# A change to a kernel

A Trainium2 kernel in raw Bass. Each change is traced through the code before it is run; then its result is given, and at the end why.

## The inputs

From the reference program:

~~~python
D_MODEL = 1024
BATCH = 1
SEQ = 256
DEPTH = 1
HEAD_DIM = 64
BRANCH_WIDTH = D_MODEL // 2
N_BRANCHES = 4
N_HEADS = BRANCH_WIDTH // HEAD_DIM
SSM_HEADS = N_HEADS
SSM_GROUPS = 2
SSM_STATE = 128
SSM_CONV = 4
SSM_CHUNK = 256
SSM_BC = SSM_GROUPS * SSM_STATE
SSM_CONV_DIM = BRANCH_WIDTH + 2 * SSM_BC
MOBA_BLOCK = 256
MOBA_TOPK = 3
MOBA_Q_CHUNK = 64
FOX_Q_BLOCK = 128
SWA_WINDOW = 128
SWA_KV_HEADS = 2
REL_BUCKETS = 32
REL_MAX_EXACT = REL_BUCKETS // 2
REL_MAX_DISTANCE = 1024
N_BIAS_HEADS = 2 * N_HEADS
D_FF = 256 * math.ceil(8 * D_MODEL / 3 / 256)
NORM_EPS = 1e-6
SPLIT_SIZES = (
    BRANCH_WIDTH,
    SSM_CONV_DIM,
    SSM_HEADS,
    3 * BRANCH_WIDTH,
    3 * BRANCH_WIDTH,
    N_HEADS,
    BRANCH_WIDTH,
    2 * SWA_KV_HEADS * HEAD_DIM,
    N_BRANCHES * D_MODEL,
)
D_IN_PROJ = sum(SPLIT_SIZES)
SPLIT_POINTS = [int(v) for v in np.cumsum(SPLIT_SIZES)[:-1]]
CHUNK = 64
Q_BLOCK = 128
N_MIX_HEADS = D_MODEL // HEAD_DIM
RWKV_DECAY_LORA = 64
def setup_inputs(seed=0):
    out = dict(first_inputs(seed))
    for name, value in second_inputs(seed + 1).items():
        if name != "x":
            out[name + "_2"] = value
    return out
def setup_inputs(seed=0):
    import zlib
    import numpy as np
    out = dict(_drawn_inputs(seed))
    spreads = {}
    factors = {'conv_b': 3.3,
     'sinks': 2.795,
     'rwkv_w2_2': 6.622,
     'rwkv_a0_2': 4.159,
     'rwkv_k_k_2': 118.866,
     'rwkv_k_a_2': 3.15,
     'rwkv_gn_g_2': 15.496,
     'rwkv_gn_b_2': 39.949,
     'mla_q_norm_g_2': 8.0,
     'mla_kv_norm_g_2': 8.0,
     'mla_q_qk_g_2': 8.0,
     'mla_k_qk_g_2': 8.0,
     'gdn_o_norm_g_2': 13.124,
     'ln_ffn_g_2': 3.564,
     'rwkv_r_k_2': 4.069}
    for name, (base, spread) in spreads.items():
        noise = np.random.default_rng([zlib.crc32(name.encode()), seed]).standard_normal(out[name].shape)
        drawn = base * np.exp(spread * noise) if base else spread * noise
        out[name] = jnp.asarray(drawn.astype(out[name].dtype))
    for name, factor in factors.items():
        out[name] = (out[name] * factor).astype(out[name].dtype)
    return out
~~~

## The kernel

This version passes the check below. Parts that the changes do not touch are left out, as marked.

~~~python
from contextlib import ExitStack
import concourse.bass as bass
from concourse import mybir
F32 = mybir.dt.float32
F32R = mybir.dt.float32r
I32 = mybir.dt.int32
ALU = mybir.AluOpType
ACT = mybir.ActivationFunctionType
AX_X = mybir.AxisListType.X
P = 128
S = 256
TT = S // P
D = 1024
KD = D // P
HD = 64
NH = 8
# ... lines 17 to 21 left out
FF1_CHUNKS, FF1_KT = 11, 22
FF2_CHUNKS, FF2_KT = 8, 32
# ... lines 24 to 27 left out
CHUNKS = [("in1", i, w) for i, w in enumerate([KD * 384] + [KD * 512] * 10)]
# ... lines 29 to 31 left out
CHUNKS += [("ffn1", i, KD * 512) for i in range(FF1_CHUNKS)]
# ... lines 33 to 35 left out
CHUNKS += [("ffn2", i, KD * 512) for i in range(FF2_CHUNKS)]
CHUNKS += [("down2", i, 4 * D) for i in range(FF2_KT // 4)]
CHUNK_AT = {(n, i): k for k, (n, i, _) in enumerate(CHUNKS)}
# ... lines 39 to 53 stand in the diff
PIECE = 2048
PIECES = [(n, i, j) for n, i, w in CHUNKS if n in SPLIT or (n == "in2" and i < SPLIT_IN2)
          for j in range(-(-w // PIECE))]
_first = PIECES.index(("out2", 0, 0))
PIECES[_first:_first + 4] = [("out2", i, j) for j in range(2) for i in range(2)]
PIECE_AT = {p: k for k, p in enumerate(PIECES)}
GATE_PIECE = 2 * 512
GATE_PIECES = [(i, j) for i in range(8) for j in range(4)]
BIAS_LOADS = [(0, 8, 0, 0), (8, 2, 0, 20), (12, 2, 2, 20), (10, 2, 4, 24), (14, 2, 6, 24)]
# ... lines 63 to 70 left out
def columns(table):
    at, out = 0, {}
# ... lines 73 to 94 left out
def ring(names, banks, start=0):
    return [(name, banks[(start + k) % len(banks)]) for k, name in enumerate(names)]
HIGH = [4, 5, 6, 7]
ALL8 = [4, 5, 6, 7, 0, 1, 2, 3]
FILLS = norm_fills(0) + [(("table",), 3)]
# ... lines 100 to 107 left out
HALVES = [(0, 1), (2, 3), (4, 5)]
BY_B, BY_K = [[(kind, g) for both in HALVES for g in both] for kind in ("by_b", "by_k")]
# ... lines 110 to 120 left out
GATE_FILL = {"rw": ("gate", 1), "gd": ("gate", 2)}
GATE_BANK = JOB_AT["in2", 6, 0] % 4
# ... lines 123 to 126 left out
        out += [(fam, "t" if lv < LEVELS - 1 else "tt", lv, g) for g in range(3)] + AFTER.get((fam, lv), [])
    return out
POST = [("du", 0), ("gst",), ("gr1", 0), ("gr1", 1), ("du", 1), ("o", 0), ("o", 1), ("o_ss",),
# ... lines 130 to 138 stand in the diff
FILLS += norm_fills(3) + [(("down2", b), 4 + b) for b in range(4)]
FILL_AT = {name: k for k, (name, _) in enumerate(FILLS)}
FILL_USES = []
_seen = [0] * 8
for _name, _b in FILLS:
    FILL_USES.append(_seen[_b])
    _seen[_b] += 1
def build(nc, x, weights, params, params2, consts, tables, rel_bias, norm_final, positions, table_dram, out):
    with ExitStack() as ctx:
# ... lines 148 to 150 left out
        def sem(name):
            if name not in sems:
                sems[name] = ctx.enter_context(nc.semaphore(name))
            return sems[name]
# ... lines 155 to 163 left out
        STAT = sb("STAT", [P, 64])
# ... lines 165 to 182 left out
        OVER_BOTH = over("OVER_BOTH", "HN", 0, [2, KD, S])
        OVER_HN, OVER_HT = OVER_BOTH[:, 0, :, :], OVER_BOTH[:, 1, :, :]
        MIX_LOW = over("MIX_LOW", "ARENA", 17408, [KD, S])
        FIRST_HIGH, FIRST_LOW = over("FIRST_HIGH", "BIAS", 0, [KD, S]), over("FIRST_LOW", "BIAS", KD * S, [KD, S])
# ... lines 187 to 201 left out
        def area(at, *shape):
            n = 1
            for v in shape:
                n *= v
            a = ARENA[:, at:at + n]
            if len(shape) == 2:
                a = a.rearrange("p (a b) -> p a b", a=shape[0])
            return a
# ... lines 210 to 216 left out
        def level_mask(lv, n=4):
            at = (0, P + HD, 2 * P + HD, 3 * P + HD, 4 * P + HD, 6 * P)[lv]
# ... lines 219 to 226 left out
        ident = cst("ident")
        ones = cst("ones")
        GT = area(0, TT, 4 * D)
        SG = area(5632, 2, 512)
        HF1 = area(6656, 2, 512)
        TANH1, RMS_ROW = area(7680, 2, 512), area(8704, S)
# ... lines 233 to 237 left out
        YB = [HN[:, 0, :].rearrange("p (t w) -> p t w", t=TT)] + [area(17920 + 1024 * i, 4, S) for i in range(3)]
# ... lines 239 to 242 left out
        XDT = area(21760, TT, BW)
# ... lines 244 to 262 left out
        STRICT = {"rw": area(15872, NM, P), "gd": area(8192, NM, P)}
# ... lines 264 to 291 left out
        YM = NF[:, 0:512].rearrange("p (t w) -> p t w", t=TT)
        Y_RW = P2[:, Y_RW_AT:Y_RW_AT + 3 * S].rearrange("p (t w) -> p t w", t=3)
        Y_MLA = NF[:, 0:512].rearrange("p (t w) -> p t w", t=2)
# ... lines 295 to 301 stand in the diff
        def job_bank(job):
            return BK[JOB_AT[job] % 4]
        def fill_arrived(eng, name):
            eng.wait_ge(sem("fills_written"), FILL_AT[name] + 1)
            return bank_of(name)
        def fill_out(ins, name):
            ins.then_inc(sem(f"fill_out{FILLS[FILL_AT[name]][1]}"), 1)
        def wait_fill_out(eng, name):
            f = FILL_AT[name]
            eng.wait_ge(sem(f"fill_out{FILLS[f][1]}"), FILL_USES[f] + 1)
        def job_arrived(eng, job):
            eng.wait_ge(sem("jobs_written"), JOB_AT[job] + 1)
            return job_bank(job)
        def job_out(ins, job):
            ins.then_inc(sem(f"job_out{JOB_AT[job] % 4}"), 1)
        def wait_job_out(eng, job):
            j = JOB_AT[job]
            eng.wait_ge(sem(f"job_out{j % 4}"), j // 4 + 1)
# ... lines 320 to 342 left out
        FIRST_HIDDEN = [(kind, 0, j) for kind in ("ffn1", "ffn2") for j in range(2)]
        def like_source(part, k):
            return part.rearrange("p k (t n) -> p k t n", t=2) if PIECES[k] in FIRST_HIDDEN else part
        CONV_SPLITS = {2: 5, 4: 6, 5: 7, 7: 8}
        def wait_piece_used(eng, k):
# ... lines 348 to 356 stand in the diff
            elif kind in ("out1", "out2"):
                eng.wait_ge(sem("jobs_written"), JOB_AT[kind, i, 1] + 1)
            elif PIECES[k + 1:k + 2] and PIECES[k + 1][0] == kind:
# ... lines 360 to 368 left out
        def wait_gate_piece_used(eng, p):
            i, j = GATE_PIECES[p]
            if j == 3:
                eng.wait_ge(sem("jobs_written"), JOB_AT["gate", i, 1] + 1)
# ... lines 373 to 386 left out
        def _(sp):
            for k, (kind, i, width) in enumerate(CHUNKS):
                if k >= NRING:
# ... lines 390 to 392 left out
                    elif (was, n, 0) in PIECE_AT:
                        sp.wait_ge(sem("pieces_split"), max(PIECE_AT[p] for p in PIECES if p[:2] == (was, n)) + 1)
                    else:
                        sp.wait_ge(sem("jobs_written"), max(JOB_AT[j] for j in JOBS if j[:2] == (was, n)) + 1)
# ... lines 397 to 429 left out
        SUMSQ, MEANSQ, RMS, RSTD = [STAT[:, 2 * i:2 * i + 2] for i in range(4)]
# ... lines 431 to 450 left out
        def _(pe):
            state = {"fill": 0, "job": 0, "operand": None}
            def wait_operand(k):
                if state["operand"] is not None:
                    if k % 2 == 0 and state["operand"][0] == "norm":
                        pe.wait_ge(sem("operand_low"), 4 * state["operand"][1] + k // 2 + 1)
                    else:
                        wait_fill_out(pe, (*state["operand"], k // 2))
                    if k == KD - 1:
                        state["operand"] = None
            def open_fill(name):
                f = state["fill"]
                assert FILLS[f][0] == name, (FILLS[f], name)
                b = FILLS[f][1]
                if FILL_USES[f]:
                    pe.wait_ge(sem(f"fill_out{b}"), FILL_USES[f])
                return BK[b]
# ... lines 468 to 473 left out
            def close_fill(ins):
                state["fill"] += 1
                ins.then_inc(sem("fills_written"), 1)
            def open_job(job):
                j = state["job"]
                assert JOBS[j] == job, (JOBS[j], job)
                if j >= 4:
                    pe.wait_ge(sem(f"job_out{j % 4}"), j // 4)
                return BK[j % 4]
            def close_job(ins):
                state["job"] += 1
                ins.then_inc(sem("jobs_written"), 1)
# ... lines 486 to 494 left out
            def keep_running(n):
                j = state["job"]
                if j >= 4:
                    pe.wait_ge(sem(f"job_out{j % 4}"), j // 4)
# ... lines 499 to 519 left out
            def split_piece(kind, i, j):
                k = PIECE_AT[kind, i, j]
                pe.wait_ge(sem("pieces_split"), k + 1)
                return piece_parts(k)
            def product3(o, left, right, first=True, last=True, at=0):
                n = len(left[0])
                for k in range(n):
                    wait_operand(at + k)
                    for a, b in ((0, 0), (0, 1), (1, 0)):
                        ins = pe.matmul(o, left[a][k], right[b][k], start=(first and k == 0 and a + b == 0),
                                        stop=(last and k == n - 1 and a == 1))
                return ins
# ... lines 532 to 539 left out
            def f_jobs_split(kind, i, high=OVER_HT, low=OVER_HN):
                for j in range(2):
                    f_job_split(kind, i, j, high, low)
# ... lines 543 to 548 left out
            def x_transposes(kind, norm, dc):
                for tt in range(TT):
                    wait_job_out(pe, (kind, dc, tt))
                for b in (2 * dc, 2 * dc + 1):
                    o = open_fill(("norm", norm, b))
                    for j in range(2):
                        for tt in range(TT):
                            k = 2 * b + j
# ... lines 557 to 566 stand in the diff
                    high, low = [part[:, k, t * P:(t + 1) * P] for part in w]
                    pe.matmul(o[:, :].rearrange("p (q n) -> p q n", q=2), high, OVER_BOTH[:, :, k, :], start=(k == 0), stop=False,
# ... lines 569 to 607 stand in the diff
                    if j == 0:
                        o = open_job((kind, i, tt))
                        state["job"] += 1
                    else:
                        o = job_bank((kind, i, tt))
# ... lines 613 to 637 left out
            first = (FIRST_HIGH, FIRST_LOW)
# ... lines 639 to 680 left out
            pe.wait_ge(sem("conv_done"), 8)
# ... lines 682 to 805 left out
            def branch_T():
                pe.wait_ge(sem("ya_ready"), 2)
                for tt in range(TT):
                    wait_job_out(pe, ("gate", 6, tt))
# ... lines 810 to 861 left out
            def down(kind, high, low, nk, ready, fills):
                o = [bank_of((fills, b)) for b in range(4)]
                for b in range(4):
                    f = FILL_AT[fills, b]
                    pe.wait_ge(sem(f"fill_out{FILLS[f][1]}"), FILL_USES[f])
                def part(c, k, b):
                    t, (tt, dc) = 2 * c + k, divmod(b, 2)
                    w = split_piece(kind, c // 2, c % 2)
                    return product3(o[b][:, :], [[part[:, t, tt * P:(tt + 1) * P]] for part in (high, low)],
                                    [[part[:, k, dc * 512:(dc + 1) * 512]] for part in w],
                                    first=(t == 0), last=(t == nk - 1))
# ... lines 873 to 887 left out
            state["operand"] = ("mix_T",)
            t_half("out1", 0, 0, OVER_HT, MIX_LOW, between=last_mix_transposes)
            t_half("out1", 0, 1, OVER_HT, MIX_LOW)
# ... lines 891 to 906 stand in the diff
            w = split_piece("in2", 0, 0)
            o = open_job(("in2", 0, 0))
            for t in range(2):
                ins = product3(o[:, t * S:(t + 1) * S], [[part[:, k, t * P:(t + 1) * P] for k in range(KD)] for part in w],
                               [[part[:, k, :] for k in range(KD)] for part in stream2])
            close_job(ins)
            w = split_piece("in2", 0, 1)
# ... lines 914 to 1020 left out
            def spread_rows(names, rows):
                banks = open_halves(*names)
                for t in range(3):
                    for c, o in enumerate(banks):
                        half = slice(c * HD, (c + 1) * HD)
# ... lines 1026 to 1239 left out
            def inverse(fam, part, after=None):
# ... lines 1241 to 1258 left out
                gate = GATE_FILL[fam]
                wait_fill_out(pe, ("gate", gate[1] - 1))
                gate_out, first, second = bank_of(gate)[:, 0:S], 2, 2 if fam == "rw" else 5
# ... lines 1262 to 1296 left out
            for b in range(4):
                if b != GATE_BANK:
                    pe.wait_ge(sem(f"fill_out{b}"), sum(bank == b for _, bank in FILLS))
# ... lines 1300 to 1343 left out
                out2(0, tt, (4,))
            for tt in range(TT):
                out2(0, tt, range(5, KD))
# ... lines 1347 to 1357 stand in the diff
            if n < 8:
                return [prm("conv_w", 8 * tap + n) for tap in range(4)], prm("conv_b", n)
            return [prm2("g_conv", 9 * tap + n - 8) for tap in range(4)], 0.0
# ... lines 1361 to 1374 left out
        def _(act):
# ... lines 1376 to 1380 left out
            act.dma_start(RELB[:, :], rel_bias).then_inc(sem("tables_in"), 16)
            def root(n, src, dst, ready, done):
                act.wait_ge(sem(ready), n)
# ... lines 1384 to 1389 stand in the diff
                    if n >= 3:
                        act.wait_ge(sem("half_sums"), 4 + n - 2)
                    wait_fill_out(act, ("down1", 2 * tt + dc))
                    junk = JUNK2[n % 3]
                else:
                    wait_job_out(act, ("out1" if m == 1 else "out2", dc, tt))
# ... lines 1396 to 1414 left out
            def scale_second(m):
                act.wait_ge(sem("token_scales"), 2 * TOKEN_NORMS[m] + 2)
                src, scale = (HN, TWO_SCALES[:, 1, 1:2]) if m == 2 else (X, RSTD[:, 1:2])
                act.activation(HN[:, 1, 512:D], src[:, 1, 512:D], ACT.Copy, scale=scale).then_inc(sem("hn1_second"), 1)
            def split_high(k):
                if k >= len(PIECES):
                    return
                kind, i, _ = PIECES[k]
                slot, turn = weight_slots(kind, i)
                if PIECES[k] == ("in1", 1, 0):
                    act.wait_ge(sem("second_weights_in"), 16)
                else:
                    act.wait_ge(sem(f"weights_in{slot}"), 16 * turn)
                if PIECES[k] == ("in2", 0, 0):
                    act.wait_ge(sem("hidden_split"), FF1_CHUNKS)
                elif PIECES[k] == ("in2", 0, 1):
                    fill_arrived(act, ("down1", 3))
                elif PIECES[k][0:2] in (("down1", 5), ("down2", 7)):
# ... lines 1433 to 1440 stand in the diff
                    wait_piece_used(act, k - 2)
                act.activation(like_source(piece_parts(k)[0], k), piece_source(k), ACT.Copy).then_inc(sem("pieces_high"), 1)
            def norm_gains(n, banks=range(4)):
                gain = [prm("norm_mix", 0, 8), prm("norm_ffn", 0, 8), prm("ln_mix", 0, 8), prm("ln_ffn", 0, 8)][n]
                high = (FIRST_HIGH, OVER_HT, IN2_HIGH, OVER_HT)[n]
                for b in banks:
                    o = fill_arrived(act, ("norm", n, b))
# ... lines 1448 to 1461 left out
            def gate_high(p):
# ... lines 1463 to 1469 left out
                act.activation(high, src, ACT.Copy).then_inc(sem("gate_high"), 1)
            def conv_tap(n, release=True):
                job, half, _ = conv_tile(n)
# ... lines 1473 to 1477 left out
                    act.wait_ge(sem("conv_done"), n - 1)
# ... lines 1479 to 1483 left out
                ins.then_inc(sem("conv_tap"), 1)
                if (half or job == ("in2", 6, 0)) and release:
                    act.wait_ge(sem("conv_tap"), n + 1)
                    act.sem_inc(sem(f"job_out{JOB_AT[job] % 4}"), 1)
            def conv_tanh(n):
                act.wait_ge(sem("conv_sum"), n + 1)
                act.activation(TH[:, n % 2, :], ACC[:, n % 2, :], ACT.Tanh).then_inc(sem("conv_tanh"), 1)
# ... lines 1491 to 1519 left out
            act.sem_inc(sem("pieces_high"), 1)
# ... lines 1521 to 1542 left out
            for tt in range(TT):
                o = job_arrived(act, ("in1", 10, tt))
                act.activation(SILZ[:, tt, :], o[:, :], ACT.Tanh, scale=0.5).then_inc(sem("z_tanh"), 1)
# ... lines 1546 to 1565 left out
            def take_probs_T(u):
# ... lines 1567 to 1571 left out
                act.activation(PT_[:, u % 2, :], probsT_bank(u)[:, 0:384], ACT.Copy).then_inc(sem("probsT_by_act"), 1)
# ... lines 1573 to 1599 left out
            def y_high(i):
# ... lines 1601 to 1614 left out
                act.activation(flat(YT_HIGH[i % 2]), flat(YB[i]), ACT.Copy).then_inc(sem("y_high"), 1)
# ... lines 1616 to 1636 left out
            out1 = PIECE_AT["out1", 0, 0]
# ... lines 1638 to 1642 left out
            split_high(out1 + 4)
            norm_gains(1, (0, 1))
            split_high(out1 + 5)
            norm_gains(1, (2, 3))
            for tt in range(TT):
# ... lines 1648 to 1664 stand in the diff
                split_high(k)
            for tt in range(TT):
                for dc in range(2):
# ... lines 1668 to 1672 left out
            for k in range(KD):
                wait_fill_out(act, ("norm", 2, k // 2))
# ... lines 1675 to 1687 left out
            act.activation(levels[HD:P, 0:5, 0:HD], levels[HD:P, 0:5, HD:P], ACT.Copy).then_inc(sem("selectors_by_act"), 1)
# ... lines 1689 to 1724 left out
            act.activation(LO[:, 1, :], LO[:, 1, :], ACT.Tanh, scale=0.5).then_inc(sem("lora_by_act"), 1)
# ... lines 1726 to 1751 left out
            act.activation(BETA, BETA, ACT.Tanh, scale=0.5).then_inc(sem("beta_tanh"), 1)
# ... lines 1753 to 1787 left out
            act.wait_ge(sem("conv_done"), 14)
            for src, dst in zip((GQ, GK), GSQ):
                act.activation(dst[:, :, :], src[:, :, :], ACT.Square).then_inc(sem("gdn_squares"), 1)
# ... lines 1791 to 1797 left out
            def gate_tanh(n):
                o = fill_arrived(act, ("gate", n))
                act.activation(GGT[:, n, :], o[:, 0:S], ACT.Tanh, scale=0.5).then_inc(sem("gg_tanh"), 1)
            for g in range(6):
# ... lines 1802 to 1804 left out
                act.activation(STRICT["rw"][:, 2 * g:2 * g + 2, :], o[:, :, 1, :], ACT.Copy).then_inc(sem("strict_by_act"), 1)
# ... lines 1806 to 1810 left out
            def inverse(fam, part, after=None):
# ... lines 1812 to 1823 left out
                act.activation(VD[fam][HD:P, :, :], UM[fam][HD:P, :, :], ACT.Copy).then_inc(sem("halves_by_act"), 1)
# ... lines 1825 to 1830 left out
            def rwkv_between(lv):
# ... lines 1832 to 1834 left out
                elif lv == 5:
# ... lines 1836 to 1840 left out
                    for q in range(2):
                        half = slice(q * HD, (q + 1) * HD)
# ... lines 1843 to 1849 left out
            def delta_between(lv):
                if lv == 2:
                    take_fill(("sa", 1), SA[:, 1, :], 384)
                elif lv == 4:
                    act.activation(OVER_HN[:, 3:5, :], Y_MLA, ACT.Copy).then_inc(sem("y2_high"), 1)
            def delta_after(lv):
# ... lines 1856 to 1864 left out
                elif lv == 5:
                    act.wait_ge(sem("y2_ready"), 1)
                    act.activation(OVER_HN[:, 0:3, :], Y_RW, ACT.Copy).then_inc(sem("y2_high"), 1)
# ... lines 1868 to 1881 left out
            for c in range(2):
                wait_fill_out(act, ("o_r", c))
                act.activation(token_half(OVER_HN[:, 5:8, :], c), token_half(Y_GD, c), ACT.Copy).then_inc(sem("y2_high"), 1)
# ... lines 1885 to 1890 left out
            for tt in range(TT):
                half_squares(4, tt, 1)
            def hidden2_high(q):
# ... lines 1894 to 1909 stand in the diff
        @block.vector
        def _(dve):
            steps = [0]
            def link(ins):
                steps[0] += 1
                ins.then_inc(sem("dve_steps"), 1)
                dve.wait_ge(sem("dve_steps"), steps[0])
            def bc(ap, shape):
                return ap.to_broadcast(shape)
# ... lines 1919 to 1947 left out
            def split_low(k):
                if k >= len(PIECES):
                    return
                dve.wait_ge(sem("pieces_high"), k + 1)
                high, low = [like_source(part, k) for part in piece_parts(k)]
                dve.tensor_tensor(low, piece_source(k), high.bitcast(F32), ALU.subtract)\
                    .then_inc(sem("pieces_split"), 1)
# ... lines 1955 to 1982 left out
            def conv_taps(n):
                job, half, _ = conv_tile(n)
# ... lines 1985 to 1987 left out
                dve.wait_ge(sem("conv_tap"), n + 1)
# ... lines 1989 to 2000 left out
                                         op0=ALU.add, op1=ALU.mult).then_inc(sem("conv_done"), 1)
# ... lines 2002 to 2064 left out
            for tt in range(TT):
                o = fill_arrived(dve, ("xs_T", tt))
                src = o[:, :].rearrange("p (h w) -> p h w", h=NH)
                dst = [t[:, tt, :].rearrange("p (h w) -> p h w", h=NH) for t in (XDT, YB[0])]
# ... lines 2069 to 2209 left out
            for i in range(4):
                for j in range(4):
# ... lines 2212 to 2216 left out
                    if (i, j) == (3, 1):
                        split_low(PIECE_AT["out1", 0, 0])
                    if (i, j) == (3, 2):
                        mix_low((0, 1))
                if i < 2:
# ... lines 2222 to 2227 stand in the diff
            def add_out(kind, dc, tt, scale):
                o = job_arrived(dve, (kind, dc, tt))
                job_out(add_to_x(o, tt, dc, scale), (kind, dc, tt))
            split_low(PIECE_AT["out1", 1, 0])
            for tt in range(TT):
                add_out("out1", 0, tt, 0.5)
            split_low(PIECE_AT["out1", 1, 1])
# ... lines 2235 to 2243 left out
            link(dve.reciprocal(RSTD, RMS))
            dve.tensor_scalar(HALF_RSTD, RSTD, 0.5, None, ALU.mult).then_inc(sem("rms_ready"), 1)
            def hidden_low(high, low, tiles, src, n):
                dve.wait_ge(sem("hidden_high"), n + 1)
                dve.tensor_tensor(flat(low[:, tiles, :]), src, flat(high[:, tiles, :]).bitcast(F32), ALU.subtract)\
# ... lines 2249 to 2274 stand in the diff
                split_low(k)
            dve.wait_ge(sem("late_in"), 32)
            for b in range(4):
                tt, dc = divmod(b, 2)
                cols = slice(dc * 512, (dc + 1) * 512)
# ... lines 2280 to 2315 left out
            def squares(m, dst, name):
                dve.tensor_tensor(dst[:, :, :], m[:, :, :], m[:, :, :], ALU.mult).then_inc(sem(name), 1)
            def means(names, dst, scale, eps, done):
# ... lines 2319 to 2323 left out
                dve.sem_inc(sem(done), 1)
# ... lines 2325 to 2330 left out
            dve.sem_inc(sem("latent_means"), 1)
# ... lines 2332 to 2375 left out
            dve.sem_inc(sem("mla_qk_ready"), 1)
# ... lines 2377 to 2485 left out
                fill_out(dve.scalar_tensor_tensor(out=m, in0=m, scalar=1.0, in1=bank_of(("gate", n))[:, 0:S],
                                                  op0=ALU.add, op1=ALU.mult), ("gate", n))
            eyes = bc(EYES.unsqueeze(1), [P, 4, HD])
            dve.wait_ge(sem("selectors_by_act"), 1)
            at = prm2("levels", P, 4 * P).rearrange("p (l w) -> p l w", l=4)
            dve.transpose(at[:, :, HD:P], at[:, :, 0:HD]).then_inc(sem("masks_turned"), 1)
            fill_arrived(dve, ("v_T", 1))
            for q in range(2):
                half = slice(q * HD, (q + 1) * HD)
                ins = dve.tensor_copy(EYES[half], negident[half, half])
            link(ins)
            def start_inverse(fam, g):
                um, tm = UM[fam][:, 4 * g:4 * g + 4, :], TMC[:, 4 * g:4 * g + 4, :]
                at = STRICT[fam][:, 4 * g:4 * g + 4, 0:HD]
# ... lines 2500 to 2637 left out
            wait_fill_out(dve, ("g_ss",))
# ... lines 2639 to 2655 left out
            wait_fill_out(dve, ("gate", 2))
# ... lines 2657 to 2670 left out
            for c in range(2):
                dve.wait_ge(sem("y2_high"), 3 + c)
                dve.tensor_tensor(token_half(OVER_HT[:, 5:8, :], c), token_half(Y_GD, c),
                                  token_half(OVER_HN[:, 5:8, :], c).bitcast(F32), ALU.subtract).then_inc(sem("y2_split"), 1)
# ... lines 2675 to 2684 left out
            dve.wait_ge(sem("half_sums"), 16)
            link(dve.tensor_tensor(SUMSQ, HALF_SUMS[:, 0, :, 0], HALF_SUMS[:, 0, :, 1], ALU.add))
            link(dve.tensor_scalar(SUMSQ, SUMSQ, 1.0 / D, EPS, ALU.mult, ALU.add))
# ... lines 2688 to 2708 stand in the diff
            for b in range(3):
                o = fill_arrived(dve, ("down2", b))
                fill_out(add_to_x(o, b // 2, b % 2, RSTD[:, b // 2:b // 2 + 1]), ("down2", b))
            o = fill_arrived(dve, ("down2", 3))
            for j in range(2):
                xs = X[:, 1, 512 + j * S:512 + (j + 1) * S]
                ins = dve.scalar_tensor_tensor(out=xs, in0=o[:, j * S:(j + 1) * S], scalar=RSTD[:, 1:2], in1=xs,
# ... lines 2716 to 2721 left out
        def _(pool):
# ... lines 2723 to 2732 left out
            pool.dma_start(table_dram, PT_[0:2 * NH, 0, :].unsqueeze(1).to_broadcast([2 * NH, P, 384])).then_inc(sem("table_stored"), 16)
            pool.wait_ge(sem("table_stored"), 16)
            def load_bias(n):
                row, heads, at, used = BIAS_LOADS[n]
# ... lines 2737 to 2740 left out
                pool.dma_start(HEAD_BIAS[:, at:at + heads, :], diagonal).then_inc(sem(f"bias_in{n}"), 16)
# ... lines 2742 to 2776 left out
            last = prm2("levels", 6 * P, HD)
            pool.memset(last, 0.0).then_inc(sem("masks_by_pool"), 1)
            for n, q in enumerate((0, HD)):
                pool.wait_ge(sem("masks_by_pool"), n + 1)
                pool.memset(last[q:q + 32, 32:HD], 1.0).then_inc(sem("masks_by_pool"), 1)
# ... lines 2782 to 2813 left out
            for g in range(3):
                pool.wait_ge(sem("inverse_started"), 3 + g + 1)
                at = strict[:, 4 * g:4 * g + 4, 0:HD]
                pool.tensor_tensor(at, at, CORNERS[:, 4 * g:4 * g + 4, :], ALU.mult).then_inc(sem("decayed_by_pool"), 1)
# ... lines 2818 to 2845 left out
        "gate": lambda i: k_tiles(splits["gate"][:, i * 512:(i + 1) * 512]),
        "branch": lambda i: k_tiles(a["w_branch"][0, i]),
        "out1": lambda i: k_tiles(a["w_out"][0][:, i * 512:(i + 1) * 512]),
        "ffn1": lambda i: k_tiles(np.concatenate([fg[:, i * 256:(i + 1) * 256], fu[:, i * 256:(i + 1) * 256]], axis=1)),
        "down1": lambda i: k_tiles(a["w_ffn_down"][0][i * 512:(i + 1) * 512]),
        "in2": lambda i: k_tiles(in2[i]),
        "out2": lambda i: k_tiles(a["w_out_2"][0][:, i * 512:(i + 1) * 512]),
        "ffn2": lambda i: k_tiles(a["w_ff1_2"][0][:, i * 512:(i + 1) * 512]),
# ... lines 2854 to 2860 left out
    def rows(v, at=0):
# ... lines 2862 to 2901 left out
    after = np.where(key >= t, 0.0, NEG)
# ... lines 2903 to 2922 left out
~~~

## The check

Each version is built for the chip and then run in the instruction-level simulator with its race detector on. The run must end, and the outputs must be finite and agree with the reference within bounds. A version can fail by a data race, a semaphore race, a deadlock, NaN or inf, wrong values, a read of memory that it has not written, or a refusal by the build. The simulator fills memory that was never written with NaN and refuses most reads of bytes that still belong to an earlier tile. The race detector takes semaphore waits and drains, with what follows from them, as order. Queue order serves between TensorE's matmuls and transposes, except in the row-tile case below; on another engine it does not order a compute instruction's write after an earlier compute instruction's read, whatever the distance. It also counts as data races, when nothing orders them, two engines on one PSUM bank and 32-partition quadrant, reads included; two matmuls from different row tiles of one tiling mode into one bank and quadrant; and two Pool instructions in which different Q7 cores both read or both write the same 16 partitions, the cores being counted from each operand's start partition. A wait on an engine's compute instruction covers its earlier compute instructions. Most reads of SBUF or PSUM bytes last written under another tensor's name are refused, padding included.

## Change 1, to the kernel above

~~~diff
--- before.py
+++ after.py
@@ -39,15 +39,16 @@
 OFFSET = [0]
 for _n, _i, _w in CHUNKS:
     OFFSET.append(OFFSET[-1] + P * _w)
+def tiles_of(chunks):
+    return [(0, j, t) for t in range(2) for j in range(2)] + [(i, j, t) for i in range(1, chunks) for j in range(2) for t in range(2)]
 JOBS = [("in1", i, j) for i in range(11) for j in range(2)]
 JOBS += [("gate", i, j) for i in range(8) for j in range(2)]
 JOBS += [("branch", i, j) for i in range(4) for j in range(4)]
 JOBS += [("out1", i, j) for i in range(2) for j in range(2)]
-JOBS += [("ffn1", i, j) for i in range(FF1_CHUNKS) for j in range(2)]
+JOBS += [("ffn1", i, j, t) for i, j, t in tiles_of(FF1_CHUNKS)]
 JOBS += [("in2", i, j) for i in range(7) for j in range({3: 3, 6: 1}.get(i, 2))]
 JOBS += [("out2", i, j) for i in range(2) for j in range(2)]
-WIDE = [(0, j, t) for t in range(2) for j in range(2)] + [(i, j, t) for i in range(1, FF2_CHUNKS) for j in range(2) for t in range(2)]
-JOBS += [("ffn2", i, j, t) for i, j, t in WIDE]
+JOBS += [("ffn2", i, j, t) for i, j, t in tiles_of(FF2_CHUNKS)]
 JOB_AT = {j: k for k, j in enumerate(JOBS)}
 SPLIT_IN2 = 3
 SPLIT = ("in1", "branch", "out1", "ffn1", "down1", "out2", "ffn2", "down2")
@@ -130,9 +131,9 @@
         ("o_r", 0), ("o_r", 1)]
 FILLS += [(("kk_r", 0), 5), (("kk_r", 1), 6), (("bonus", 0), 7), (("bonus", 1), 4),
           (("b_T",), 6), (("k_T",), 7), (("v_T", 0), 4), (("v_T", 1), 6)]
-FILLS += list(zip(BY_B, (7, 4, 3, 0, 6, 7))) + [(("g_ss",), 5), (("gate", 0), GATE_BANK), (("yM_T",), 4)]
+FILLS += list(zip(BY_B, (7, 4, 1, 2, 6, 7))) + [(("g_ss",), 5), (("gate", 0), GATE_BANK), (("yM_T",), 4)]
 _lists = [BY_K + inverse_fills("rw"), [("sa", 0)] + inverse_fills("gd")]
-_banks = ring(_lists[0] + _lists[1], [3, 0, 5, 6, 7, 4, 2])
+_banks = ring(_lists[0] + _lists[1], [1, 2, 5, 6, 7, 4, 0])
 FILLS += _banks[:len(_lists[0])] + [(GATE_FILL["rw"], GATE_BANK)]
 FILLS += _banks[len(_lists[0]):] + [(GATE_FILL["gd"], GATE_BANK)]
 FILLS += ring(POST, HIGH)
@@ -295,7 +296,8 @@
         Y_GD = HT[:, 5:8, :]
         def y2_low(k):
             return Y_RW_LOW[:, k, :] if k < 3 else Y_MLA_LOW[:, k - 3, :] if k < 5 else OVER_HT[:, k, :]
-        HF2, CROSS = area(24576, 2, 512), area(25600, 2, S)
+        HF2 = area(24576, 2, 512)
+        CROSS = {"ffn1": area(8960, 2, S), "ffn2": area(25600, 2, S)}
         BK = [ctx.enter_context(nc.psum_tensor(f"bank{i}", [P, 512], F32)) for i in range(8)]
         def bank_of(name):
             return BK[FILLS[FILL_AT[name]][1]]
@@ -348,9 +350,9 @@
             kind, i, j = PIECES[k]
             if (kind, i) in TOKEN_CHUNKS and j == 0:
                 eng.wait_ge(sem("first_halves"), TOKEN_CHUNKS.index((kind, i)) + 1)
-            elif kind == "ffn2":
+            elif kind in ("ffn1", "ffn2"):
                 eng.wait_ge(sem("jobs_written"), JOB_AT[kind, i, j, 1] + 1 if i else JOB_AT[kind, 0, 1, j] + 1)
-            elif kind in ("ffn1", "in1", "in2"):
+            elif kind in ("in1", "in2"):
                 eng.wait_ge(sem("jobs_written"), JOB_AT[kind, i, j] + 1)
             elif kind == "branch":
                 eng.wait_ge(sem("jobs_written"), JOB_AT[kind, i, 2 * j + 1] + 1)
@@ -557,10 +559,6 @@
                             ins = pe.transpose(o[:, j * S + tt * P:j * S + (tt + 1) * P],
                                                X[:, tt, k * P:(k + 1) * P], ident)
                     close_fill(ins)
-            def hidden_tile(o, n, w, t, ks):
-                return product3(o[:, n * S:(n + 1) * S], [[part[:, k, t * P:(t + 1) * P] for k in ks] for part in w],
-                                [[part[:, k, :] for k in ks] for part in (OVER_HT, OVER_HN)],
-                                first=(ks[0] == 0), last=(ks[-1] == KD - 1), at=ks[0])
             def wide_tile(o, w, t, ks):
                 for k in ks:
                     wait_operand(k)
@@ -569,39 +567,30 @@
                               skip_group_check=True)
                     ins = pe.matmul(o[:, 0:S], low, OVER_HT[:, k, :], start=False, stop=(k == KD - 1), skip_group_check=True)
                 return ins
-            def wide_start(norm, between):
+            def wide_start(kind, norm, between, factors=None):
                 state["operand"] = ("norm", norm)
                 lower, upper = range(4), range(4, KD)
-                w = split_piece("ffn2", 0, 0)
-                a = open_job(("ffn2", 0, 0, 0))
+                w = split_piece(kind, 0, 0)
+                a = open_job((kind, 0, 0, 0))
                 wide_tile(a, w, 0, lower)
                 x_transposes(*between)
                 state["job"] += 1
-                b = open_job(("ffn2", 0, 1, 0))
+                b = open_job((kind, 0, 1, 0))
                 state["job"] -= 1
                 wide_tile(b, w, 1, lower)
                 close_job(wide_tile(a, w, 0, upper))
                 close_job(wide_tile(b, w, 1, upper))
-                w = split_piece("ffn2", 0, 1)
+                w = split_piece(kind, 0, 1)
                 for j in range(2):
-                    o = open_job(("ffn2", 0, j, 1))
+                    if j and factors:
+                        factors()
+                    o = open_job((kind, 0, j, 1))
                     close_job(wide_tile(o, w, j, range(KD)))
-            def hidden_start(kind, norm, between):
-                state["operand"] = ("norm", norm)
-                lower, upper = range(4), range(4, KD)
-                w = split_piece(kind, 0, 0)
-                a = open_job((kind, 0, 0))
-                hidden_tile(a, 0, w, 0, lower)
-                x_transposes(*between)
-                state["job"] += 1
-                b = open_job((kind, 0, 1))
-                state["job"] -= 1
-                hidden_tile(b, 0, w, 1, lower)
-                hidden_tile(a, 0, w, 0, upper)
-                hidden_tile(b, 0, w, 1, upper).then_inc(sem("first_hidden_read"), 1)
-                w = split_piece(kind, 0, 1)
-                close_job(hidden_tile(a, 1, w, 0, range(KD)))
-                return b, w
+            def wide_rest(kind, chunks):
+                for i, j, t in tiles_of(chunks)[4:]:
+                    w = split_piece(kind, i, j)
+                    o = open_job((kind, i, j, t))
+                    close_job(wide_tile(o, w, t, range(KD)))
             def t_half(kind, i, j, high, low, ready=None, between=None):
                 w = split_piece(kind, i, j)
                 for tt in range(TT):
@@ -891,16 +880,15 @@
             t_half("out1", 1, 0, OVER_HT, MIX_LOW)
             x_transposes("out1", 1, 0)
             t_half("out1", 1, 1, OVER_HT, MIX_LOW)
-            b, w = hidden_start("ffn1", 1, ("out1", 1, 1))
-            pe.wait_ge(sem("rms_ready"), 1)
-            o = open_fill(("rms_row",))
-            for tt in range(TT):
-                ins = pe.matmul(o[:, tt * P:(tt + 1) * P], RSTD[:, tt:tt + 1].to_broadcast([P, P]), ident,
-                                start=True, stop=True)
-            close_fill(ins)
-            close_job(hidden_tile(b, 1, w, 1, range(KD)))
-            for i in range(1, FF1_CHUNKS):
-                f_jobs_split("ffn1", i)
+            def rms_row():
+                pe.wait_ge(sem("rms_ready"), 1)
+                o = open_fill(("rms_row",))
+                for tt in range(TT):
+                    ins = pe.matmul(o[:, tt * P:(tt + 1) * P], RSTD[:, tt:tt + 1].to_broadcast([P, P]), ident,
+                                    start=True, stop=True)
+                close_fill(ins)
+            wide_start("ffn1", 1, ("out1", 1, 1), rms_row)
+            wide_rest("ffn1", FF1_CHUNKS)
             down("down1", HID1_HIGH, HID1_LOW, FF1_KT, lambda t: pe.wait_ge(sem("hidden_split"), t // 2 + 1), "down1")
             norm_transposes(2, (4, 3, 2))
             stream2 = (IN2_HIGH, IN2_LOW)
@@ -1347,11 +1335,8 @@
             out2(1, 0, range(4, KD))
             x_transposes("out2", 3, 0)
             out2(1, 1, range(4, KD))
-            wide_start(3, ("out2", 3, 1))
-            for i, j, t in WIDE[4:]:
-                w = split_piece("ffn2", i, j)
-                o = open_job(("ffn2", i, j, t))
-                close_job(wide_tile(o, w, t, range(KD)))
+            wide_start("ffn2", 3, ("out2", 3, 1))
+            wide_rest("ffn2", FF2_CHUNKS)
             down("down2", HID2_HIGH, HID2_LOW, FF2_KT,
                  lambda t: pe.wait_ge(sem("hidden_split"), FF1_CHUNKS + t // 2 + 1), "down2")
         def conv_weights(n):
@@ -1384,6 +1369,11 @@
                 act.activation(dst, src, ACT.Sqrt).then_inc(sem(done), 1)
             def warm_root():
                 act.activation(SPARE, SMALL[0], ACT.Sqrt)
+            def cross_out(kind, n, tile):
+                o = job_arrived(act, (kind, *tile))
+                if n >= 2:
+                    wait_job_out(act, (kind, *tiles_of({"ffn1": FF1_CHUNKS, "ffn2": FF2_CHUNKS}[kind])[n - 2]))
+                act.activation(CROSS[kind][:, n % 2, :], o[:, 0:S], ACT.Copy).then_inc(sem("cross_by_act"), 1)
             def half_squares(m, tt, dc):
                 n = 2 * (2 * tt + dc)
                 if m == 2:
@@ -1433,8 +1423,6 @@
                     wait_piece_used(act, k - (3 if PIECES[k] in OWN_PARTS else 2))
                 elif kind == "ffn2" and PIECES[k] in FIRST_HIDDEN:
                     wait_piece_used(act, PIECE_AT["out2", 1, 0])
-                elif PIECES[k] == ("ffn1", 1, 0):
-                    act.wait_ge(sem("first_hidden_read"), 1)
                 elif PIECES[k] == ("in1", 2, 0):
                     wait_piece_used(act, PIECE_AT["in1", 0, 0])
                 elif k >= 2 and kind != "out2" and PIECES[k] != ("in1", 1, 0):
@@ -1648,17 +1636,20 @@
                 half_squares(1, tt, 1)
             act.wait_ge(sem("rms_sums"), 1)
             act.activation(RMS, SUMSQ, ACT.Sqrt, bias=SMALL[0], scale=1.0 / D).then_inc(sem("rms_root"), 1)
-            for c in range(FF1_CHUNKS):
-                k = PIECE_AT["ffn1", c, 0]
-                split_high(k + 2)
-                wait_job_out(act, ("ffn1", c, 0))
-                if c >= 2:
-                    wait_job_out(act, ("ffn1", c - 2, 1))
-                act.activation(TANH1[:, c % 2, :], SG[:, c % 2, :], ACT.Tanh, scale=0.5).then_inc(sem("ffn_tanh"), 1)
-                split_high(k + 3)
+            def hidden1_high(c):
                 act.wait_ge(sem("hidden_ready"), c + 1)
                 act.activation(flat(HID1_HIGH[:, 2 * c:2 * c + 2, :]), HF1[:, c % 2, :], ACT.Copy)\
                     .then_inc(sem("hidden_high"), 1)
+            for n, (c, j, t) in enumerate(tiles_of(FF1_CHUNKS)):
+                cross_out("ffn1", n, (c, j, t))
+                if n % 2:
+                    split_high(PIECE_AT["ffn1", 0, 0] + n // 2 + 2)
+                if (j, t) == (0, 1):
+                    act.wait_ge(sem("gates_scaled"), c + 1)
+                    act.activation(TANH1[:, c % 2, :], SG[:, c % 2, :], ACT.Tanh, scale=0.5).then_inc(sem("ffn_tanh"), 1)
+                if c and (j, t) == (0, 0):
+                    hidden1_high(c - 1)
+            hidden1_high(c)
             in2 = PIECE_AT["in2", 0, 0]
             warm_root()
             for k in range(PIECE_AT["down1", 0, 0] + 2, in2 + 1):
@@ -1894,16 +1885,15 @@
                 act.wait_ge(sem("hidden_ready"), FF1_CHUNKS + q + 1)
                 act.activation(flat(HID2_HIGH[:, 2 * q:2 * q + 2, :]), HF2[:, q % 2, :], ACT.Copy)\
                     .then_inc(sem("hidden_high"), 1)
-            for n, (c, j, t) in enumerate(WIDE):
+            for n, (c, j, t) in enumerate(tiles_of(FF2_CHUNKS)):
                 q = 2 * c + j
-                if n % 2 == 0:
+                cross_out("ffn2", n, (c, j, t))
+                if n % 2:
                     split_high(PIECE_AT["ffn2", 0, 0] + n // 2 + 2)
-                o = job_arrived(act, ("ffn2", c, j, t))
-                if n >= 2:
-                    wait_job_out(act, ("ffn2", *WIDE[n - 2]))
-                act.activation(CROSS[:, n % 2, :], o[:, 0:S], ACT.Copy).then_inc(sem("cross_by_act"), 1)
-                if q and t:
+                if q and t == 0 and c:
                     hidden2_high(q - 1)
+                if q == 1 and t:
+                    hidden2_high(0)
             hidden2_high(q)
             for k in range(PIECE_AT["down2", 0, 0] + 2, len(PIECES)):
                 split_high(k)
@@ -2222,6 +2212,11 @@
                     y_low(i + 2)
             split_low(PIECE_AT["out1", 0, 1])
             mix_low((2, 3))
+            def add_cross(kind, n, tile, dst):
+                crossed = 4 * FF1_CHUNKS if kind == "ffn2" else 0
+                dve.wait_ge(sem("cross_by_act"), crossed + n + 1)
+                o, half = job_bank((kind, *tile)), slice(tile[2] * S, (tile[2] + 1) * S)
+                job_out(dve.tensor_tensor(dst[:, half], o[:, S:2 * S], CROSS[kind][:, n % 2, :], ALU.add), (kind, *tile))
             def add_to_x(o, tt, dc, scale):
                 xs = X[:, tt, dc * 512:(dc + 1) * 512]
                 return dve.scalar_tensor_tensor(out=xs, in0=o[:, :], scalar=scale, in1=xs, op0=ALU.mult, op1=ALU.add)
@@ -2249,26 +2244,29 @@
                     .then_inc(sem("hidden_split"), 1)
             def hidden1_low(c):
                 hidden_low(HID1_HIGH, HID1_LOW, slice(2 * c, 2 * c + 2), HF1[:, c % 2, :], c)
-            for c in range(FF1_CHUNKS):
-                split_low(PIECE_AT["ffn1", c, 0] + 2)
-                if c == 0:
-                    o = fill_arrived(dve, ("rms_row",))
-                    fill_out(dve.tensor_copy(RMS_ROW, o[:, 0:S]), ("rms_row",))
-                    wait_fill_out(dve, ("rms_row",))
-                sg = SG[:, c % 2, :]
-                o = job_arrived(dve, ("ffn1", c, 0))
-                job_out(dve.tensor_tensor(sg.rearrange("p (t w) -> p t w", t=2), o[:, :].rearrange("p (t w) -> p t w", t=2),
-                                          bc(RMS_ROW.unsqueeze(1), [P, 2, S]), ALU.mult), ("ffn1", c, 0))
-                if c:
+            for n, (c, j, t) in enumerate(tiles_of(FF1_CHUNKS)):
+                sg, hidden = SG[:, c % 2, :], HF1[:, c % 2, :]
+                if c >= 2 and t == 0:
+                    dve.wait_ge(sem("hidden_split" if j else "hidden_ready"), c - 1)
+                add_cross("ffn1", n, (c, j, t), hidden if j else sg)
+                if (j, t) == (0, 1):
+                    if c == 0:
+                        o = fill_arrived(dve, ("rms_row",))
+                        fill_out(dve.tensor_copy(RMS_ROW, o[:, 0:S]), ("rms_row",))
+                        wait_fill_out(dve, ("rms_row",))
+                    wait_job_out(dve, ("ffn1", c, 0, 1))
+                    tiles = sg.rearrange("p (t w) -> p t w", t=2)
+                    dve.tensor_tensor(tiles, tiles, bc(RMS_ROW.unsqueeze(1), [P, 2, S]), ALU.mult).then_inc(sem("gates_scaled"), 1)
+                elif (j, t) == (1, 1):
+                    dve.wait_ge(sem("ffn_tanh"), c + 1)
+                    link(dve.scalar_tensor_tensor(out=sg, in0=TANH1[:, c % 2, :], scalar=1.0, in1=sg,
+                                                  op0=ALU.add, op1=ALU.mult))
+                    wait_job_out(dve, ("ffn1", c, 1, 1))
+                    dve.tensor_tensor(hidden, hidden, sg, ALU.mult).then_inc(sem("hidden_ready"), 1)
+                if n % 2:
+                    split_low(PIECE_AT["ffn1", 0, 0] + n // 2 + 2)
+                if c and (j, t) == (0, 0):
                     hidden1_low(c - 1)
-                dve.wait_ge(sem("ffn_tanh"), c + 1)
-                link(dve.scalar_tensor_tensor(out=sg, in0=TANH1[:, c % 2, :], scalar=1.0, in1=sg,
-                                              op0=ALU.add, op1=ALU.mult))
-                o = job_arrived(dve, ("ffn1", c, 1))
-                dve.tensor_tensor(HF1[:, c % 2, :], sg, o[:, :], ALU.mult).then_inc(sem("hidden_ready"), 1)
-                dve.wait_ge(sem("hidden_ready"), c + 1)
-                dve.sem_inc(sem(f"job_out{JOB_AT['ffn1', c, 1] % 4}"), 1)
-                split_low(PIECE_AT["ffn1", c, 0] + 3)
             hidden1_low(c)
             in2 = PIECE_AT["in2", 0, 0]
             for k in range(PIECE_AT["down1", 0, 0] + 2, in2 + 1):
@@ -2688,21 +2686,21 @@
             link(dve.reciprocal(RSTD, SUMSQ))
             def hidden2_low(q):
                 hidden_low(HID2_HIGH, HID2_LOW, slice(2 * q, 2 * q + 2), HF2[:, q % 2, :], FF1_CHUNKS + q)
-            for n, (c, j, t) in enumerate(WIDE):
+            for n, (c, j, t) in enumerate(tiles_of(FF2_CHUNKS)):
                 q = 2 * c + j
                 m = HF2[:, q % 2, :]
-                if n % 2 == 0:
-                    split_low(PIECE_AT["ffn2", 0, 0] + n // 2 + 2)
-                dve.wait_ge(sem("cross_by_act"), n + 1)
                 if q >= 2 and t == 0:
                     dve.wait_ge(sem("hidden_split"), FF1_CHUNKS + q - 1)
-                o = job_bank(("ffn2", c, j, t))
-                job_out(dve.tensor_tensor(m[:, t * S:(t + 1) * S], o[:, S:2 * S], CROSS[:, n % 2, :], ALU.add), ("ffn2", c, j, t))
+                add_cross("ffn2", n, (c, j, t), m)
                 if t:
                     wait_job_out(dve, ("ffn2", c, j, t))
                     dve.scalar_tensor_tensor(out=m, in0=m, scalar=0.0, in1=m, op0=ALU.max, op1=ALU.mult).then_inc(sem("hidden_ready"), 1)
-                    if q:
-                        hidden2_low(q - 1)
+                if n % 2:
+                    split_low(PIECE_AT["ffn2", 0, 0] + n // 2 + 2)
+                if q and t == 0 and c:
+                    hidden2_low(q - 1)
+                if q == 1 and t:
+                    hidden2_low(0)
             hidden2_low(q)
             for k in range(PIECE_AT["down2", 0, 0] + 2, len(PIECES)):
                 split_low(k)
~~~

### Trace

1. The diff, in order.
- `tiles_of` is added. The ffn1 jobs become 4-tuples, 44 instead of 22.
- Fill banks change: `BY_B` uses 1,2 instead of 3,0, and the ring becomes `[1, 2, 5, 6, 7, 4, 0]`.
- `CROSS` becomes a dict, with a new ffn1 area at 8960.
- `wait_piece_used` treats ffn1 like ffn2.
- PE: `hidden_tile` and `hidden_start` go. `wide_start` gains `kind` and `factors`, `wide_rest` is added, and the rms_row fill moves between jobs.
- ACT: `cross_out` is added, the `first_hidden_read` wait is removed, and the ffn1 and ffn2 loops are reordered.
- DVE: `add_cross` and semaphore `gates_scaled` are added, and both loops are rewritten.

2. Job numbers. in1 22, gate 16, branch 16 and out1 4 give 58, so ffn1 occupies 58..101. in2 has 14 jobs, 102..115; out2 is 116..119; ffn2 is 120..151. Formerly in2 was 80..93 and out2 94..97. The shift is 22, so each later job's bank moves by +2 mod 4.
`GATE_BANK` goes 1 to 3. The last four in2 jobs had banks 2,3,0,1 and now have 0,1,2,3. The fills on 3, 0 and 2 must become 1, 2 and 0, which is what the new lists say. Bank 3 also holds the early `("table",)` fill, so, unless a left-out entry of `FILLS` is on bank 3 too, the gate fill has one earlier use and `open_fill` waits `fill_out3 >= 1`. The former BY_B fill on bank 3 waited for that same increment, so it is produced. Before out2 the loop skips only `GATE_BANK`, again the bank of the last out2 job (119 % 4 = 3). The waits joining low-bank fills to in2 jobs are not all printed.

3. Does the PE use the right weight columns? The old `hidden_start` used piece (0,0) for half 0 of both a and b, and piece (0,1) for half 1. The new order is (0,0,0),(0,1,0) from piece (0,0) with columns 0 and 1, then (0,0,1),(0,1,1) from piece (0,1). Same mapping, and `FIRST_HIDDEN` already lists ffn1. For i >= 1, piece (i,j) with column t matches `f_jobs_split`.
`wide_tile` leaves high×HN plus low×HT in 0:S and high×HT in S:2S, and the sum is the same three products. OVER_BOTH[0] and [1] are the OVER_HN and OVER_HT formerly read, after the same `wait_operand`. The first matmul has start at k=0, which clears the bank's bits; no second group opens in that bank.

4. PE start. Job 58 is on bank 2, 59 on bank 3, and `state["job"]` goes 58, 59, 58, then closes to 60. Job 60 is on bank 0 and needs `job_out0 >= 15`, which is job 56 out. Then `rms_row()`, then job 61. Could the rms wait hang? DVE reaches `rms_ready` and ACT reaches `rms_root` before their ffn1 loops, both fed by out1. DVE asks for rms_row at n=2, after job 60 and before it needs job 61. No cycle there.

5. Pieces. At n=1 ACT splits piece 2, (1,0), and falls to `wait_piece_used(act, k - 2)`: piece (0,0) needs `jobs_written >= 60`, already met by `cross_out` of n=1. This replaces `first_hidden_read` and covers both readers. At n=3, piece (1,1) waits 62, which is job 61. At n=5, piece (2,0) waits for job (1,0,1), 63, written: the same tile. At n=43 the index is 23, down1's second piece, and the next loop begins at down1+2. DVE's `split_low` follows `pieces_high`, so PE's reads of the low part are ordered through ACT. PE needs piece (1,0) at job 62, and both engines issue it at n=1.

6. `CROSS` handshake. ACT n writes slot n%2 after `wait_job_out` of tile n-2, whose increment is on DVE's read. DVE waits `cross_by_act >= n+1`. In ffn2, `crossed` is 44, equal to the ffn1 increments, so n=0 waits 45. Only ACT increments it. ACT's bank read ends before DVE's begins, and PE reopens the bank only at `job_out` from DVE. The add has one PSUM input and one SBUF input, on 128 partitions, 256 wide: legal.

7. SG. n=0 writes half 0 and n=2 writes half 1. `wait_job_out(dve, ("ffn1", c, 0, 1))` covers both DVE writes before the in-place scale. RMS_ROW is read after its `wait_fill_out`. ACT's tanh waits `gates_scaled >= c+1`. DVE's overwrite waits `ffn_tanh >= c+1`, which also proves the scale finished. At c=2 the rewrite waits `hidden_ready >= 1`, the product of c=0, which is after the linked overwrite. At c=10 it waits 9, c=8's product. TANH1 slot reuse: `gates_scaled` of c is a DVE instruction later than the reader at c-2.

8. HF1. n=1 and n=3 write its halves; the product waits `wait_job_out(..., 1, 1)` and the `link`. ACT reads after `hidden_ready`, DVE low after `hidden_high`. At c=2, j=1, t=0 the rewrite waits `hidden_split >= 1`; `hidden1_low(0)` was issued at n=4, so the producer precedes the wait. At c=10 it waits 9 = chunk 8, split at n=36. The final `hidden1_high(10)` and `hidden1_low(10)` complete 11.

9. Deadlock at a middle trip, n=4: ACT makes cross 5, then waits `hidden_ready 1`, which DVE gives at n=3 from cross 4 and tanh 1 (ACT n=2). DVE's n=4 low waits ACT's high, which sits after cross 5. At n=5 ACT splits, then waits `gates_scaled 2`, which needs only cross 6, already issued. No cycle.

10. ffn2 loop. n=2 finishes q=0 and n=3 finishes q=1, then `hidden2_high(0)` and low(0) run. n=4 (q=2) waits `hidden_split >= 12`, given at n=3, then low(1). n=6 (q=3) waits 13, given at n=4. The rewrite of HF2[0] at n=4 follows low(0); low(1) reads HF2[1]. The last odd n is 31, index 17, again followed by down2+2.

11. Arithmetic: gate times rms, times (1+tanh), times the unscaled up half, as before. The ffn2 value is also unchanged.

12. Space: CROSS ffn1 covers 8960..9471, directly behind RMS_ROW (8704..8959). GT (0..8191), MIX_LOW (17408..19455), YB and XDT do not meet it. STRICT["gd"] at 8192 does, but belongs to the second layer, after down1. HID1_LOW's place is in left-out lines. If it began at 8960, its data would be overwritten; no printed line shows that. Hard-coded banks or old 3-tuple ffn1 names in unseen lines remain equally open.

13. Weighing: every printed wait closes. The riskiest new access is ACT's write into the ffn1 CROSS area; slot reuse is closed by `wait_job_out` of tile n-2, while its placement rests on unseen layout. The bank rotation matches the shift of the jobs. The forecast is that it will pass.

Verdict before the run: it passes the check (chance of passing: 79 in 100).

### Result

The version passed the check. It also gave the right result on a Trainium2 chip.

## Why change 1 passed

A near version failed with a data race:

~~~text
PsumBankConflict: PSUM bank conflict (core 0): PE WRITE(bank3) and the earlier Activation READ(bank3) both use PSUM bank 3, partitions 0-31, and nothing orders them: the earlier instruction is Activation instruction #485 and engine PE is only synchronized with Activation instructions through #481.
Prior Instruction I-7977 : ACT Activation wait:S[conv_done]>=15 out=[dt.float32@ARENA_set+25088:[[26112, 128], [1, 256]]] in=[dt.float32@bank3_set:[[512, 128], [1, 256]], 0, dt.float32@BIAS_set+70:[[4096, 128], [1, 1]], 0] func=ActivationFunctionType.Copy  update:S[conv_tap]++1
[cut]
~~~

From that version to this one:

~~~diff
--- before.py
+++ after.py
@@ -132,7 +132,7 @@
 FILLS += [(("kk_r", 0), 5), (("kk_r", 1), 6), (("bonus", 0), 7), (("bonus", 1), 4),
           (("b_T",), 6), (("k_T",), 7), (("v_T", 0), 4), (("v_T", 1), 6)]
-FILLS += list(zip(BY_B, (7, 4, 3, 0, 6, 7))) + [(("g_ss",), 5), (("gate", 0), GATE_BANK), (("yM_T",), 4)]
+FILLS += list(zip(BY_B, (7, 4, 1, 2, 6, 7))) + [(("g_ss",), 5), (("gate", 0), GATE_BANK), (("yM_T",), 4)]
 _lists = [BY_K + inverse_fills("rw"), [("sa", 0)] + inverse_fills("gd")]
-_banks = ring(_lists[0] + _lists[1], [3, 0, 5, 6, 7, 4, 2])
+_banks = ring(_lists[0] + _lists[1], [1, 2, 5, 6, 7, 4, 0])
 FILLS += _banks[:len(_lists[0])] + [(GATE_FILL["rw"], GATE_BANK)]
 FILLS += _banks[len(_lists[0]):] + [(GATE_FILL["gd"], GATE_BANK)]
~~~

The easiest break is in how fills share PSUM banks 0 to 3 with jobs. `open_fill` waits only on `fill_out` of its bank, never on `job_out`, so each low-bank fill in the changed lists depends on some other wait that its bank's last in2 job is out. With 22 more ffn1 jobs, in2 becomes 102 to 115 instead of 80 to 93, and each bank moves by 2 mod 4. `("in2", 6, 0)` goes from job 93, bank 1, to job 115, bank 3.

The near version already had those jobs, but still `(7, 4, 3, 0, 6, 7)` and the ring from 3, 0. Its message shows an Activation Copy with `conv_done>=15`. By `act.wait_ge(sem("conv_done"), n - 1)` that is tap 16, reading bank 3, the bank of job 115. A PE write there was ordered only through Activation #481, not #485; it is likely the third `BY_B` fill, since the message as printed does not name it.

`(7, 4, 1, 2, 6, 7)` and `[1, 2, 5, 6, 7, 4, 0]` rotate the fills with the jobs, leaving bank 3 to `GATE_BANK`, which follows `JOB_AT` by itself. The exact PE waits are left out. The rule is in the message and in the Trainium skill on PSUM: two engines on one bank and quadrant must be ordered.

The trace in hindsight. The forecast was right. Step 2 decided it: it recounted in2 as 102 to 115 and found that the low-bank fills had to move by 2. It did not say what an unrotated list would hit: tap 16 of the last in2 job, still being read on bank 3. Step 2's "has one earlier use" for bank 3 rests on left-out entries of `FILLS`, and it admitted that the waits joining fills to in2 jobs are not all printed. Step 12 left open the place of `HID1_LOW` and any hard-coded banks or old job names; the passing run, with a right result on the chip, settles that these did no visible harm.

To carry over. When a change alters the number of jobs that take PSUM banks in rotation, recompute the bank of every later job and move each hard-coded fill bank that relied on a particular job having left it, because here `open_fill` waits only for earlier fills.
